# A change to a kernel

A Trainium2 kernel in raw Bass. Each change is traced through the code before it is run; then its result is given, and at the end why.

## The inputs

From the reference program:

~~~python
D_MODEL = 1024
BATCH = 1
SEQ = 512
DEPTH = 2
N_A_LAYERS = DEPTH // 2
N_B_LAYERS = DEPTH - N_A_LAYERS
EXPAND = 2
D_A = EXPAND * D_MODEL
POOL_WINDOWS = (2, 4, 8, 16)
N_POOL_GROUPS = len(POOL_WINDOWS)
POOL_GW = D_A // N_POOL_GROUPS
ATTN_PAIRS = ((128, 1), (512, 4), (2048, 16))
N_GROUPS = len(ATTN_PAIRS)
N_HEADS = 16
HEAD_DIM = D_MODEL // N_HEADS
D_B = N_HEADS * HEAD_DIM
BLK = 128
DN_ALPHA = (2 * DEPTH) ** 0.25
DN_BETA = (8 * DEPTH) ** -0.25
LN_EPS = 1e-5
NEG_INF = -1e30
DEPTH_2 = 1
MIX_W = 1024
CONV_K = 3
CONV_GROUPS = 8
HEAD_DIM_2 = 64
N_KV = 4
HPG = N_HEADS // N_KV
KV_W = N_KV * HEAD_DIM_2
L_CMP = 32
STRIDE_CMP = 16
CMP_HIDDEN = 128
L_SEL = 64
N_SEL_BLOCKS = 16
WINDOW = 512
Q_BLOCK = 16
CHUNK = 128
GM_GROUPS = 8
GM_GW = MIX_W // GM_GROUPS
N_BRANCH = 3
EPS = 1e-6
NEG = -1e30
A_OFF = 0
A_COLS = 4 * MIX_W
B_OFF = A_OFF + A_COLS
B_COLS = 2 * MIX_W + 6 * KV_W + 3 * N_HEADS
C_OFF = B_OFF + B_COLS
C_COLS = 3 * MIX_W
G_OFF = C_OFF + C_COLS
def setup_inputs(seed=0):
    out = dict(first_inputs(seed))
    for name, value in second_inputs(seed + 1).items():
        if name != "x":
            out[name + "_2"] = value
    for name, value in third_inputs(seed + 2).items():
        if name != "x":
            out[name + "_3"] = value
    return out
def setup_inputs(seed=0):
    import zlib
    import numpy as np
    out = dict(_drawn_inputs(seed))
    spreads = {}
    factors = {'norm2_w_3': 3.184}
    for name, (base, spread) in spreads.items():
        noise = np.random.default_rng([zlib.crc32(name.encode()), seed]).standard_normal(out[name].shape)
        drawn = base * np.exp(spread * noise) if base else spread * noise
        out[name] = __import__('jax').numpy.asarray(drawn.astype(out[name].dtype))
    for name, factor in factors.items():
        out[name] = (out[name] * factor).astype(out[name].dtype)
    return out
~~~

## The kernel

This version passes the check below. Parts that the changes do not touch are left out, as marked.

~~~python
import math
import numpy as np
import concourse.bass as bass
from concourse import mybir
from contextlib import ExitStack
F32 = mybir.dt.float32
F32R = mybir.dt.float32r
ACT = mybir.ActivationFunctionType
ALU = mybir.AluOpType
AX = mybir.AxisListType
P = 128
S = 512
D = 1024
KT = D // P
# ... lines 15 to 19 left out
RING = 8
NBANK = 4
N_CMP = 31
FT = 22
# ... lines 24 to 27 left out
LEVELS = 7
# ... lines 29 to 34 stand in the diff
    ("g_pre", 8), ("g_post", 8), ("c_2", 8), ("b_ada", 24), ("conv_w", 24), ("conv_b", 8),
# ... lines 36 to 42 left out
    at, out = 0, {}
# ... lines 44 to 51 left out
def hybrid_jobs():
    pre = [(n, i) for n in ("kc", "vc", "ks", "kw") for i in range(2)] + [("v", q) for q in range(4)]
    pre += [("q", 0), ("z", 0)]
    gates = early_gates()
    mods = [("mod", g) for g in range(MOD_FIRST, 12)]
    slots = []
    for p in range(KT):
        slots.append(("z", p) if p else gates.pop(0))
        slots.append(("q", p + 1) if p + 1 < KT else gates.pop(0))
# ... lines 61 to 68 stand in the diff
    for m in range(KT):
# ... lines 70 to 75 left out
            order += [("c", m // 2)]
# ... lines 77 to 83 stand in the diff
            return ctx.enter_context(nc.sbuf_tensor(name, [P, n], F32))
# ... lines 85 to 96 left out
        def sem(name):
            phase_sems.append(nc.alloc_semaphore(name=name))
            return phase_sems[-1]
        def lasting(name):
            return ctx.enter_context(nc.semaphore(name))
        arena = sb("arena", ARENA * S)
        arena_at = nc.sbuf_base - ARENA * S * 4
        rounded = {}
        def as_r(t0, n):
            if (t0, n) not in rounded:
                rounded[t0, n] = nc.alloc_sbuf_tensor_at(f"arena_r_{t0}_{n}", [P, n * S], F32R,
                                                         offset=arena_at + t0 * S * 4)
            return rounded[t0, n][:, 0:n * S]
        ring = sb("ring", RING * 1024)
        ring_at = nc.sbuf_base - RING * 1024 * 4
        par = sb("par", NPAR)
        con = sb("con", NCON)
        small = sb("small", 256)
# ... lines 115 to 120 stand in the diff
            return ring[:, s * 1024:(s + 1) * 1024].rearrange("p (b m) -> p b m", m=S)
        def tiles(t0, n):
            return arena[:, t0 * S:(t0 + n) * S].rearrange("p (k n) -> p k n", n=S)
# ... lines 124 to 130 left out
        w_in = [lasting(f"w_in{s}") for s in range(RING)]
        w_used = lasting("w_used")
# ... lines 133 to 141 left out
        ring_r = [nc.alloc_sbuf_tensor_at(f"ring_r{s}", [P, 1024], F32R, offset=ring_at + s * 4096)
                  for s in range(RING)]
# ... lines 144 to 147 left out
        def to_split(t0, n):
            for t in range(t0, t0 + n):
# ... lines 150 to 161 stand in the diff
            return ring_r[t % RING][:, 0:1024]
        def halve_tiles(pool, t0, n, by_act=()):
            highs = 0
            for t in range(t0, t0 + n):
                i = split_no[t]
                src = ring[:, t % RING * 1024:(t % RING + 1) * 1024]
# ... lines 168 to 170 left out
                else:
                    pool.wait_ge(w_in[t % RING], 16 * (t // RING + 1))
# ... lines 173 to 176 left out
                nc.gpsimd.tensor_tensor(lo_part(t), src, hi_part(t).bitcast(F32), ALU.subtract)
                pool.drain().then_inc(w_split, 1)
        def parts_of(t, width=P):
            return (w.rearrange("p (b m) -> p b m", m=width) for w in (hi_part(t), lo_part(t)))
        def three(out, w_hi, w_lo, a_hi, a_lo, start, stop):
# ... lines 182 to 188 stand in the diff
                bank_take(pe, bank)
# ... lines 190 to 198 stand in the diff
                pe.wait_ge(w_split, split_no[t] + 1)
                bank_take(pe, bank)
                parts.append((bank, *parts_of(t)))
            for k in range(KT):
                pe.wait_ge(lo_sem, k + 1)
                for i, (bank, w_hi, w_lo) in enumerate(parts):
# ... lines 205 to 217 left out
        def residual_norm(block, w0, per_out, a_hi, a_lo, a_sem, resid, z, h, h_hi, h_lo, sq0, scale_of,
# ... lines 219 to 236 left out
            def _(pe):
                for m in range(KT):
                    if m < begun:
# ... lines 240 to 242 left out
                        w_hi, w_lo = parts_of(w0)
# ... lines 244 to 268 left out
            def _(dve):
                for m in range(KT):
                    if m < begun:
# ... lines 272 to 275 left out
                        nc.vector.tensor_tensor(z[:, m], z[:, m], psum[:, m % 4], ALU.add).then_inc(bk_free[m % 4], 1)
                    else:
                        dve.wait_ge(w_used, tiles_used(m))
                        nc.vector.scalar_tensor_tensor(z[:, m], resid[:, m], ALPHA, psum[:, m % 4],
                                                       ALU.mult, ALU.add).then_inc(bk_free[m % 4], 1)
# ... lines 281 to 287 left out
                for k in range(KT):
                    nc.vector.tensor_tensor(z[:, k], z[:, k], psum[:, 4], ALU.subtract).then_inc(centred, 1)
                dve.drain().then_inc(bk_free[4], 1)
                dve.wait_ge(rooted_s, 1)
                def low(k):
# ... lines 293 to 295 left out
                    nc.vector.tensor_tensor(h_lo[k], h[:, k], h_hi[k].bitcast(F32),
                                            ALU.subtract).then_inc(h_lo_in, 1)
# ... lines 298 to 328 left out
        def mod_group(pe, t0, vec, bank):
            bank_take(pe, bank)
            for q in range(4):
                t = t0 + q
                pe.wait_ge(w_in[t % RING], 16 * (t // RING + 1))
# ... lines 334 to 337 left out
        def mod_row(act, t0, row, bank, row_in):
            act.wait_ge(w_used, t0 + 4)
            nc.scalar.activation(row, psum[:, bank], ACT.Copy).then_inc(bk_free[bank], 1)
# ... lines 341 to 358 left out
        def mod_out(dve, g, dst, n_vec, bias, bank, turned):
# ... lines 360 to 365 left out
            last.then_inc(bk_free[bank], 1)
        def first_block(block):
# ... lines 368 to 398 left out
            def _(sp):
                load_tiles(sp, 0, 1)
                for k in range(KT):
                    sp.dma_start(x_in[:, k], d["x_t"][k * P:(k + 1) * P]).then_inc(x_got[k], 16)
                load_tiles(sp, 1, RING - 1)
                sp.dma_start(con[:], d["con"]).then_inc(con_got, 16)
                sp.dma_start(par[:], d["par"]).then_inc(par_got, 16)
# ... lines 406 to 410 left out
            def _(pe):
                for t in range(C0):
                    tile_columns(pe, t, t % 4, x_hi, x_lo, lo_sem=x_lo_in if t == 0 else None)
# ... lines 414 to 440 left out
            def _(dve):
# ... lines 442 to 446 left out
                for k in range(KT):
                    dve.wait_ge(x_hi_in, k + 1)
                    nc.vector.tensor_tensor(x_lo[k], x_in[:, k], x_hi[k].bitcast(F32),
                                            ALU.subtract).then_inc(x_lo_in, 1)
                def low(o):
                    dve.wait_ge(p_hi_in, o + 1)
                    nc.vector.tensor_tensor(p_lo[o], pl[:, o], p_hi[o].bitcast(F32),
                                            ALU.subtract).then_inc(p_lo_in, 1)
# ... lines 455 to 485 left out
            def _(pe):
                for j in range(8):
                    t = C0 + j
                    pe.wait_ge(w_split, split_no[t] + 1)
                    w_hi, w_lo = parts_of(t)
# ... lines 491 to 539 left out
            def _(pe):
                for i in range(6):
                    g = i % 3
                    for q in range(4):
                        t = V0 + 4 * i + q
                        pe.wait_ge(w_split, split_no[t] + 1)
                        w_hi, w_lo = parts_of(t, S)
# ... lines 547 to 642 left out
            def _(pe):
# ... lines 644 to 660 left out
                def output_begin(m):
                    pe.wait_ge(w_split, split_no[O0 + m] + 1)
                    w_hi, w_lo = parts_of(O0 + m)
# ... lines 664 to 717 left out
            def _(dve):
# ... lines 719 to 747 left out
                def low(p):
                    dve.wait_ge(o_hi_in, p + 1)
                    nc.vector.tensor_tensor(o_lo[p], gated[:, p], o_hi[p].bitcast(F32),
                                            ALU.subtract).then_inc(o_lo_in, 1)
                def begun(m):
                    dve.wait_ge(w_used, O0 + m + 1)
                    nc.vector.scalar_tensor_tensor(z_b[:, m], h[:, m], ALPHA, psum[:, 1], ALU.mult,
                                                   ALU.add).then_inc(bk_free[1], 1)
# ... lines 756 to 829 left out
        def hybrid_block(block, squared, summed_k):
            T0 = w_at[0]
            pre, slots, post = hybrid_jobs()
            jobs = pre + slots + post
            at, t = {}, T0 + 8
            for job in jobs:
# ... lines 836 to 842 stand in the diff
            P0 = at[post[0]]
# ... lines 844 to 871 left out
            gates = arena[:, 58 * S + 124:58 * S + 316]
# ... lines 873 to 890 left out
            def _(sp):
                sp.dma_start(tiles(46, 1)[:, 0, 0:KT * 48], d["w_gl"]).then_inc(gl_w_in, 16)
                for i in range(2):
                    sp.dma_start(stack[i][:, 4], d["pos"][:, i * HS:(i + 1) * HS]).then_inc(pos_in, 16)
# ... lines 895 to 908 left out
            def _(pe):
# ... lines 910 to 922 left out
                for q in range(4):
                    w = at["v", q]
                    pe.wait_ge(w_split, split_no[w] + 1)
                    w_hi, w_lo = parts_of(w, S)
# ... lines 927 to 1028 left out
            def _(dve):
# ... lines 1030 to 1036 left out
                def low(k):
                    dve.wait_ge(h_hi_in, k + 1)
                    nc.vector.tensor_tensor(h_lo[k], h[:, k], h_hi[k].bitcast(F32),
                                            ALU.subtract).then_inc(h_lo_in, 1)
# ... lines 1041 to 1052 left out
                nc.vector.tensor_tensor(wgl_lo, wgl, wgl_hi.bitcast(F32), ALU.subtract).then_inc(wgl_lo_in, 1)
# ... lines 1054 to 1160 left out
            def _(act):
# ... lines 1162 to 1169 left out
                def evacuate(job):
                    kind, m = job
# ... lines 1172 to 1211 left out
                nc.scalar.activation(gates, psum[:, 3, 0:192], ACT.Copy).then_inc(bk_free[3], 1)
# ... lines 1213 to 1241 left out
            def _(dve):
                dve.wait_ge(rel_in, 32)
                def front(n):
# ... lines 1245 to 1254 left out
                    nc.vector.scalar_tensor_tensor(score[b][:, 0:N_CMP], cdist[:, N_CMP * i:N_CMP * (i + 1)],
                                                   slope, psum[:, 2, 0:N_CMP], ALU.mult,
                                                   ALU.add).then_inc(qk_free, 1)
# ... lines 1258 to 1260 left out
                    nc.vector.tensor_reduce(nmax[b][:, 1:3], score[b][:, 32:32 + 2 * w].rearrange(
                        "p (c w) -> p c w", c=2), axis=AX.X, op=ALU.max, negate=True).then_inc(max_done, 1)
# ... lines 1263 to 1277 left out
                def evacuate(job):
                    kind, m = job
# ... lines 1280 to 1292 left out
                def gate_conv(job):
                    kind, m = job
# ... lines 1295 to 1329 left out
            tab_got, ws_ready, g0_in = sem("p_tab_in"), sem("p_ws_ready"), sem("p_g0_in")
# ... lines 1331 to 1333 left out
            yn_hi, yn_lo = singles(70, KT), singles(24, KT)
# ... lines 1335 to 1342 stand in the diff
            sig2 = tiles(48, KT)
# ... lines 1344 to 1360 left out
            n_lo_in = sem("p_n_lo")
# ... lines 1362 to 1366 left out
            hn, n_hi, n_lo = tiles(8, KT), singles(16, KT), singles(24, KT)
# ... lines 1368 to 1379 stand in the diff
                    pe.wait_ge(o_sq, m + 1)
                    nc.tensor.matmul(psum[:, 7], mean_d, sqo[:, m % 2], start=(m == 0),
                                     stop=(m == KT - 1)).then_inc(o_sum, 1)
                def spatial(g):
                    b = 4 + g % 2
                    bank_take(pe, b)
                    nc.tensor.matmul(psum[:, b].rearrange("p (n i) -> p n i", i=P), ones,
                                     bs[:, g * P:(g + 1) * P].unsqueeze(1).to_broadcast([1, 4, P]),
                                     start=True, stop=False, skip_group_check=True)
                    for n in range(4):
                        last = nc.tensor.matmul(psum[:, b, n * P:(n + 1) * P], vt[:, n, g * P:(g + 1) * P],
                                                ws[:, g], start=False, stop=(n == 3), skip_group_check=True)
# ... lines 1392 to 1397 stand in the diff
                        one(job, yc_hi, yc_lo, yc_lo_in if m == 0 else None)
                    elif kind == "br1":
                        one(job, yn_hi, yn_lo, yn_lo_in if m == 0 else None)
                    elif kind == "gv":
                        q = m % 4
                        pe.wait_ge(w_split, split_no[at[job]] + 1)
                        w_hi, w_lo = parts_of(at[job], S)
                        for kk in range(2):
                            k = 2 * q + kk
                            for j in range(4):
# ... lines 1408 to 1411 left out
                                nc.tensor.matmul(psum[:, b], h_hi[k][:, cols_], w_hi[:, kk], start=(k == 0), stop=False)
# ... lines 1413 to 1419 stand in the diff
                            pe.wait_ge(gv_ready, 1)
                        spatial(m)
                        one(job, h_hi, h_lo)
                    elif kind == "br2":
# ... lines 1424 to 1436 left out
                for hd in range(KT):
# ... lines 1438 to 1445 left out
                    for t in range(2):
                        w = CT0 + 2 * hd + t
                        pe.wait_ge(w_split, split_no[w] + 1)
                        w_hi, w_lo = parts_of(w)
                        for k in range(KT):
                            if hd == 0 and t == 0:
                                pe.wait_ge(c_lo_in, k + 1)
                            last = three(psum[:, b, t * CTX:(t + 1) * CTX], w_hi[:, k], w_lo[:, k], ctx_hi[k],
                                         ctx_lo[k], k == 0, k == KT - 1)
                        last.then_inc(w_used, 1)
# ... lines 1456 to 1461 stand in the diff
                                                fill=0.0, base=0, channel_multiplier=-1)
                        pool.drain().then_inc(ws_ready, 1)
                    halve_tiles(pool, at[job], 1)
# ... lines 1465 to 1471 stand in the diff
                for k in range(KT):
# ... lines 1473 to 1477 left out
                    nc.scalar.activation(mg_hi[m], mg[:, m], ACT.Copy).then_inc(mg_hi_in, 1)
# ... lines 1479 to 1485 stand in the diff
                            act.wait_ge(w_used, at["br0", KT - 1] + 1)
                            act.dma_start(ln_bc, d["ln_bc"]).then_inc(tab_got, 16)
                            act.dma_start(arena[:, 36 * S:38 * S], d["w_s"]).then_inc(tab_got, 16)
                            act.dma_start(bs, d["b_s"]).then_inc(tab_got, 16)
                        if kind == "br2":
# ... lines 1491 to 1496 left out
                            if m == KT - 1:
                                high_m(m)
                                act.wait_ge(ctx_got, 16)
# ... lines 1500 to 1506 stand in the diff
                            act.dma_start(sig2[:, 0:EARLY_G2], gate_store[KT:KT + EARLY_G2].rearrange(
                                "k p n -> p k n")).then_inc(g2_got, 16)
                        if m % 4 == 3:
                            act.wait_ge(w_used, at[job] + 1)
                            for j in range(4):
                                b = 4 + j if m < 4 else j
                                nc.scalar.activation(vt[:, j, m // 4 * S:(m // 4 + 1) * S], psum[:, b],
# ... lines 1514 to 1520 stand in the diff
# ... lines 1521 to 1526 left out
# ... lines 1527 to 1533 stand in the diff
                            act.drain().then_inc(root_in, 1)
                    elif kind == "gz":
# ... lines 1536 to 1550 left out
                    else:
# ... lines 1552 to 1562 left out
                        if 2 <= m < 6:
                            for k in (2 * m - 4, 2 * m - 3):
                                act.wait_ge(c_scaled, k + 1)
                                nc.scalar.activation(ctx_hi[k], ctx_h[:, k], ACT.Identity, scale=a1c[:, k:k + 1],
                                                     bias=mod3[:, k, 1:2])
# ... lines 1568 to 1573 stand in the diff
                nc.scalar.activation(psum[:, 7], sto[:, 0], ACT.Exp, scale=-0.5).then_inc(o_root, 1)
# ... lines 1575 to 1598 left out
            def _(dve):
                def cut_low(lo, src, hi, hi_sem, lo_sem):
                    for k in range(KT):
                        dve.wait_ge(hi_sem, k + 1)
                        nc.vector.tensor_tensor(lo[k], src[:, k], hi[k].bitcast(F32),
                                                ALU.subtract).then_inc(lo_sem, 1)
# ... lines 1605 to 1623 left out
                for m in range(KT):
                    branch(("br1", m), sig1, g1_in, False)
                dve.wait_ge(gv_in, 1)
                for j in range(4):
                    for g in range(2):
                        nc.vector.bn_stats(stats[:, 12 * j + 6 * g:12 * j + 6 * g + 6], vt[:, j, g * S:(g + 1) * S])
                dve.drain()
# ... lines 1631 to 1649 stand in the diff
                    dve.wait_ge(yg_hi_in, m + 1)
                    nc.vector.tensor_tensor(yg_lo[m], yg[:, m], yg_hi[m].bitcast(F32),
                                            ALU.subtract).then_inc(yg_lo_in, 1)
# ... lines 1653 to 1664 left out
                def low_m(m):
                    dve.wait_ge(mg_hi_in, m + 1)
                    nc.vector.tensor_tensor(mg_lo[m], mg[:, m], mg_hi[m].bitcast(F32),
                                            ALU.subtract).then_inc(mg_lo_in, 1)
# ... lines 1669 to 1675 left out
                def low_ctx(k):
                    dve.wait_ge(c_hi_in, k + 1)
                    nc.vector.tensor_tensor(ctx_lo[k], ctx_h[:, k], ctx_hi[k].bitcast(F32),
                                            ALU.subtract).then_inc(c_lo_in, 1)
# ... lines 1680 to 1686 left out
                for k in range(KT):
# ... lines 1688 to 1690 left out
                    nc.vector.tensor_tensor(x[:, k], x[:, k], zo[:, k], ALU.add).then_inc(x_done, 1)
                def low_n(k):
                    dve.wait_ge(n_hi_in, k + 1)
                    nc.vector.tensor_tensor(n_lo[k], hn[:, k], n_hi[k].bitcast(F32), ALU.subtract).then_inc(n_lo_in, 1)
                dve.wait_ge(x_root, 1)
                for k in range(KT):
                    nc.vector.tensor_tensor(hn[:, k], x[:, k], psum[:, 6], ALU.mult).then_inc(x_scaled, 1)
# ... lines 1698 to 1700 left out
                low_n(KT - 1)
# ... lines 1702 to 1716 stand in the diff
            ctx_hi, ctx_lo, gates_c = context_tiles()
# ... lines 1718 to 1721 left out
            ones = arena[:, 77 * S + 256:77 * S + 512]
# ... lines 1723 to 1726 left out
# ... lines 1727 to 1732 stand in the diff
                halve_tiles(pool, T0, H0 - T0)
                halve_tiles(pool, END, 4)
            @block.vector
            def _(dve):
                nc.vector.memset(ones, 1.0)
# ... lines 1738 to 1746 left out
            def _(pe):
# ... lines 1748 to 1756 left out
                for g in range(2):
                    for q in range(4):
                        t = T0 + 4 * g + q
                        pe.wait_ge(w_split, split_no[t] + 1)
                        w_hi, w_lo = parts_of(t, S)
                        for kk in range(2):
                            k = 2 * q + kk
                            if g == 0:
                                pe.wait_ge(n_lo_in, k + 1)
# ... lines 1766 to 1780 left out
            def _(act):
# ... lines 1782 to 1804 left out
                def values(g):
                    act.wait_ge(w_used, T0 + 4 * g + 4)
                    for j in range(6):
# ... lines 1808 to 1810 left out
                        else:
# ... lines 1812 to 1817 stand in the diff
                        values(0)
# ... lines 1819 to 1871 left out
            PART = {"f": 0, "b": 1, "q": 2, "g": 3}
# ... lines 1873 to 1916 left out
                dve.drain().then_inc(head_done, 1)
# ... lines 1918 to 1933 stand in the diff
                        pe.wait_ge(w_split, split_no[t] + 1)
                        bank_take(pe, b)
                    w_hi, w_lo = parts_of(t)
                    for k in range(4 * half, 4 * half + 4):
                        last = three(psum[:, b], w_hi[:, k], w_lo[:, k], n_hi[k], n_lo[k], k == 0, k == KT - 1)
# ... lines 1939 to 1999 left out
            @block.scalar
# ... lines 2001 to 2007 stand in the diff
                    nc.scalar.activation(k_s[t][:, hd % 2], psum[:, t], ACT.Sigmoid,
# ... lines 2009 to 2011 left out
                def logs(hd):
# ... lines 2013 to 2023 stand in the diff
# ... lines 2024 to 2067 left out
                def tail_sigmoid(i):
                    act.wait_ge(w_used, END + 2 * i + 1)
# ... lines 2070 to 2118 left out
            def _(dve):
# ... lines 2120 to 2151 left out
                def diff(s):
# ... lines 2153 to 2160 left out
                    shape = [P, S // (2 * w), w]
# ... lines 2162 to 2168 left out
                def fill(s):
# ... lines 2170 to 2173 left out
                    lo, hi = halves(lev[(s + 1) % 3][:, 0], level)
# ... lines 2175 to 2180 left out
                def diagonal(s):
                    hd = s // NS
                    dve.wait_ge(sc_done, s - 2)
                    nc.vector.tensor_tensor(lev[(s + 1) % 3][:, 0], k_s[0][:, hd % 2], k_s[1][:, hd % 2],
                                            ALU.add).then_inc(lev_done, 1)
# ... lines 2186 to 2258 left out
        def recurrent_tail(block, mod, a2, head_done, out_done, b_in, y_hi_in, sig_b0, outputs, mean_square, squares,
# ... lines 2260 to 2263 left out
            n_hi, n_lo = singles(16, KT), singles(24, KT)
# ... lines 2265 to 2282 left out
            END = D0 + FT
            to_split(T0 + 4, END - T0 - 4)
            bank, turn = {}, {0: 0, 3: 0}
# ... lines 2286 to 2326 left out
            def _(pe):
# ... lines 2328 to 2330 left out
                def one(job):
                    kind, m = job
# ... lines 2333 to 2366 left out
            def _(act):
# ... lines 2368 to 2375 left out
                def sigmoid(job):
                    kind, m = job
# ... lines 2378 to 2418 left out
            def _(dve):
# ... lines 2420 to 2448 left out
                for m in range(KT):
# ... lines 2450 to 2474 left out
                    if m == KT - 1:
                        dve.drain()
                        dve.wait_ge(pe_taps_done, 1)
                        nc.vector.tensor_tensor(cv[:, m], cv[:, m], psum[:, tap_bank],
                                                ALU.add).then_inc(bk_free[tap_bank], 1)
# ... lines 2480 to 2483 left out
                for k in range(KT):
                    nc.vector.tensor_tensor(cv[:, k], cv[:, k], psum[:, 6], ALU.subtract).then_inc(centred, 1)
# ... lines 2486 to 2488 left out
                def low_c(k):
                    dve.wait_ge(c_hi_in, k + 1)
                    nc.vector.tensor_tensor(c_lo[k], cv[:, k], y_hi[k].bitcast(F32),
                                            ALU.subtract).then_inc(c_lo_in, 1)
# ... lines 2493 to 2509 left out
            def _(pe):
# ... lines 2511 to 2513 left out
                for m in range(KT):
                    tile_columns(pe, O0 + m, m % 4, m_hi, m_lo, lo_sem=mg_lo_in if m == 0 else None)
# ... lines 2516 to 2521 left out
            def _(dve):
                def low(m):
                    dve.wait_ge(mg_hi_in, m + 1)
                    nc.vector.tensor_tensor(m_lo[m], mg[:, m], m_hi[m].bitcast(F32),
                                            ALU.subtract).then_inc(mg_lo_in, 1)
# ... lines 2527 to 2540 left out
                for m in range(KT):
                    dve.wait_ge(w_used, O0 + m + 1)
                    nc.vector.scalar_tensor_tensor(x[:, m], psum[:, m % 4], mod[:, 16 + m, 0:1], x[:, m],
                                                   ALU.mult, ALU.add).then_inc(bk_free[m % 4], 1)
# ... lines 2545 to 2550 left out
                def low2(k):
                    dve.wait_ge(h_hi_in, k + 1)
                    nc.vector.tensor_tensor(h_lo[k], h2[:, k], h_hi[k].bitcast(F32),
                                            ALU.subtract).then_inc(h_lo_in, 1)
# ... lines 2555 to 2635 left out
            def _(dve):
# ... lines 2637 to 2658 left out
                def low(f):
                    dve.wait_ge(gt_hi_in, f + 1)
                    nc.vector.tensor_tensor(t_lo[f], gt[:, f], t_hi[f].bitcast(F32),
                                            ALU.subtract).then_inc(gt_lo_in, 1)
# ... lines 2663 to 2675 left out
            def _(pe):
                for m in range(KT):
                    bank_take(pe, m % 4)
                    for k in range(FT):
# ... lines 2680 to 2685 left out
                        w_hi, w_lo = parts_of(t)
# ... lines 2687 to 2696 left out
            def _(dve):
                for m in range(KT):
                    dve.wait_ge(w_used, D0 + -(-(m + 1) * FT // KT))
                    nc.vector.scalar_tensor_tensor(x[:, m], psum[:, m % 4], mod[:, 40 + m, 0:1], x[:, m],
                                                   ALU.mult, ALU.add).then_inc(bk_free[m % 4], 1)
# ... lines 2702 to 2736 left out
            def _(sp):
                for m in (0, 1, 5, 2, 3, 6, 4, 7):
                    if m < 5:
                        sp.wait_ge(o_ready, m + 1)
                    else:
                        sp.wait_ge(o_ready2, m - 4)
# ... lines 2743 to 2758 stand in the diff
    b = w.reshape(k // P, P, n // P, P).transpose(2, 0, 1, 3).reshape(-1, 8, P, P)
    return b.transpose(0, 2, 1, 3).reshape(-1, P, 1024)
def wide_blocks(w):
    k, n = w.shape
    b = w.reshape(k // (2 * P), 2, P, n // S, S).transpose(3, 0, 2, 1, 4)
    return b.reshape(-1, P, 1024)
# ... lines 2765 to 2773 left out
def host(inp):
# ... lines 2775 to 2779 left out
    mod = wide_blocks(a["w_mod_3"][0])
# ... lines 2781 to 2783 left out
        at = P * pr
# ... lines 2785 to 2789 left out
    ada = wide_blocks(a["w_ada_2"][0])
    out_b = blocks(a["w_out_b"][0])
# ... lines 2792 to 2794 left out
    b0 = 4 * D
# ... lines 2796 to 2801 stand in the diff
    kind = {"kc": blocks(w[:, kv:kv + 256]), "vc": blocks(w[:, kv + 256:kv + 512]),
            "ks": blocks(w[:, kv + 512:kv + 768]), "kw": blocks(halves_turned(w[:, kv + 1024:kv + 1280])),
            "v": wide_blocks(np.concatenate([w[:, kv + 768:kv + 1024], w[:, kv + 1280:kv + 1536]], axis=1)),
            "q": blocks(q_w), "z": blocks(z_w), "cb": blocks(w[:, 0:D]), "cg": blocks(w[:, D:2 * D]),
            "xin": blocks(w[:, 2 * D:3 * D]), "cz": blocks(w[:, 3 * D:4 * D]),
# ... lines 2807 to 2813 stand in the diff
                         for c, m in filter(None, pre + slots + post)]
    gl = w[:, kv + 1536 + D:c0]
# ... lines 2816 to 2828 left out
    for name, key in (("g_pre", "g_pre_2"), ("g_post", "g_post_2"), ("c_2", "c_2"),
                      ("b_ada", "b_ada_2"), ("conv_w", "conv_w_2"), ("conv_b", "conv_b_2")):
# ... lines 2831 to 2845 stand in the diff
    for name, key in (("b_mod", "b_mod_3"), ("norm1_w", "norm1_w_3"), ("gnorm_w", "hg_gnorm_w_3"),
# ... lines 2847 to 2893 left out
    (first, second, third), par, extra, a = host(inputs)
# ... lines 2895 to 2904 left out
~~~

## The check

Each version is built for the chip and then run in the instruction-level simulator with its race detector on. The run must end, and the outputs must be finite and agree with the reference within bounds. A version can fail by a data race, a semaphore race, a deadlock, NaN or inf, wrong values, a read of memory that it has not written, or a refusal by the build. The simulator fills memory that was never written with NaN and refuses most reads of bytes that still belong to an earlier tile.

## Change 1, to the kernel above

~~~diff
--- before.py
+++ after.py
@@ -29,6 +29,7 @@
 EARLY = 6
 MOD_FIRST = 8
 EARLY_G2 = 6
+HEAD_TILES = 32
 ARENA = 84
 PARAMS = [
     ("scale_a", 16), ("ln_g", 16), ("ln_b", 16),
@@ -61,8 +62,14 @@
         slots += [("cg", p), ("xin", p), gates.pop(0), ("cb", p), ("cz", p)]
         slots.append(gates.pop(0) if p % 2 else mods.pop(0))
     early = early_gates()
-    post = [(n, m) for n in ("g1", "br0", "br1", "gv", "u", "gz", "g2", "br2", "o")
+    work = [(n, m) for n in ("g1", "br0", "br1", "gv", "u", "gz", "g2", "br2", "o")
             for m in range(KT) if (n, m) not in early]
+    post = []
+    for i, job in enumerate(work):
+        done = sum(c == "park" for c, _ in post)
+        if done < min(HEAD_TILES, max(0, i - 3) * HEAD_TILES // (len(work) - 9)):
+            post.append(("park", done))
+        post.append(job)
     return pre, slots, post
 def tail_order():
     order = [("b", 0), ("a", 0), ("b", 1), ("a", 1)]
@@ -77,7 +84,7 @@
     return order + [("c", m) for m in range(3, KT)]
 def build(nc, d, out_t):
     weights = d["weights"]
-    n_tiles = weights.shape[0]
+    n_tiles = weights.shape[0] + 2 * HEAD_TILES
     ctx = ExitStack()
     with ctx:
         def sb(name, n):
@@ -115,6 +122,8 @@
         vecs = sb("vecs", 512)
         psum = ctx.enter_context(nc.psum_tensor("psum", [P, 8, S], F32))
         gate_store = nc.dram_tensor("gate_store", (KT + EARLY_G2, P, S), F32).ap()
+        half_store = nc.dram_tensor("half_store", (HEAD_TILES, 2, P, 1024), F32).ap()
+        halves_from = []
         def slot(s):
             return ring[:, s * 1024:(s + 1) * 1024].rearrange("p (b m) -> p b m", m=P)
         def wide(s):
@@ -150,12 +159,19 @@
                 split_no[t] = splits[0]
                 split_tiles[splits[0]] = t
                 splits[0] += 1
+        def stored_half(t):
+            return t - halves_from[0] if halves_from else -1
         def load_tiles(sp, t0, n):
             for t in range(t0, min(t0 + n, n_tiles)):
                 if t >= RING:
                     sp.wait_ge(w_used, t - RING + 1)
-                sp.dma_start(ring[:, t % RING * 1024:(t % RING + 1) * 1024],
-                             weights[t]).then_inc(w_in[t % RING], 16)
+                i = stored_half(t)
+                if 0 <= i < 2 * HEAD_TILES:
+                    sp.dma_start(lo_part(t).bitcast(F32), half_store[i // 2, i % 2]
+                                 ).then_inc(w_in[t % RING], 16)
+                else:
+                    sp.dma_start(ring[:, t % RING * 1024:(t % RING + 1) * 1024],
+                                 weights[t if i < 0 else t - 2 * HEAD_TILES]).then_inc(w_in[t % RING], 16)
         def hi_part(t):
             return as_r(HB + 2 * (split_no[t] % NHI), 2)
         def lo_part(t):
@@ -182,7 +198,7 @@
             nc.tensor.matmul(out, w_hi, a_hi, start=start, stop=False)
             nc.tensor.matmul(out, w_hi, a_lo, start=False, stop=False)
             return nc.tensor.matmul(out, w_lo, a_hi, start=False, stop=stop)
-        def tile_columns(pe, t, bank, hi, lo, k0=0, n_k=KT, lo_sem=None):
+        def tile_columns(pe, t, bank, hi, lo, k0=0, n_k=KT, lo_sem=None, kept=None):
             pe.wait_ge(w_split, split_no[t] + 1)
             w_hi, w_lo = parts_of(t)
             if k0 == 0:
@@ -190,9 +206,11 @@
             for k in range(KT):
                 if lo_sem is not None:
                     pe.wait_ge(lo_sem, k0 + k + 1)
+                if kept is not None and k == KT - 1:
+                    pe.wait_ge(*kept)
                 last = three(psum[:, bank], w_hi[:, k], w_lo[:, k], hi[k0 + k], lo[k0 + k],
                              k0 + k == 0, k0 + k == n_k - 1)
-            last.then_inc(w_used, 1)
+            last.then_inc(w_used, 1 if kept is None else 2)
         def tiles_together(pe, jobs, hi, lo, lo_sem):
             parts = []
             for t, bank in jobs:
@@ -836,7 +854,7 @@
                 if job is None:
                     continue
                 at[job] = t
-                if job[0] != "mod":
+                if job[0] not in ("mod", "park"):
                     to_split(t, 1)
                 t += 4 if job[0] == "mod" else 1
             END = t
@@ -1335,8 +1353,16 @@
             vt = arena[:, 62 * S:70 * S].rearrange("p (j n) -> p j n", j=4)
             ln_bc = arena[:, 32 * S:36 * S]
             bs = arena[0:1, 38 * S:40 * S]
-            ones = arena[0:1, 60 * S:60 * S + P]
-            stats = arena[:, 61 * S:61 * S + 64]
+            ones = vecs[0:1, 0:P]
+            stats = vecs[:, P:P + 64]
+            park_r = as_r(60, 2)
+            park_hi_in, park_lo_in, parked = sem("p_park_hi"), sem("p_park_lo"), sem("p_parked")
+            high_after, before = {}, []
+            for job in post:
+                if job[0] == "park":
+                    high_after.setdefault(before[-5 if len(before) >= 5 else 0], []).append(job[1])
+                else:
+                    before.append(job)
             yg = tiles(24, KT)
             yg_hi, yg_lo = singles(70, KT), singles(24, KT)
             zg = tiles(56, 2)
@@ -1368,12 +1394,15 @@
             sqx, stx = tiles(72, 2), tiles(76, 2)
             CT0 = END
             to_split(CT0, 2 * KT)
-            singles_post = [job for job in post if job[0] != "gv"]
+            singles_post = [job for job in post if job[0] not in ("gv", "park")]
             pbank = {job: (i + 1) % 4 for i, job in enumerate(singles_post)}
             @block.tensor
             def _(pe):
+                def kept(job):
+                    before = post[post.index(job) - 1]
+                    return (parked, 32 * (before[1] + 1)) if before[0] == "park" else None
                 def one(job, hi, lo, lo_sem=None):
-                    tile_columns(pe, at[job], pbank[job], hi, lo, lo_sem=lo_sem)
+                    tile_columns(pe, at[job], pbank[job], hi, lo, lo_sem=lo_sem, kept=kept(job))
                 def sum_z(m):
                     if m == 0:
                         bank_take(pe, 7)
@@ -1392,6 +1421,8 @@
                     last.then_inc(sp_done, 1)
                 for job in post[1:]:
                     kind, m = job
+                    if kind == "park":
+                        continue
                     if kind in ("g1", "u", "g2"):
                         one(job, h_hi, h_lo)
                     elif kind == "br0":
@@ -1413,7 +1444,9 @@
                                 nc.tensor.matmul(psum[:, b], h_lo[k][:, cols_], w_hi[:, kk], start=False, stop=False)
                                 last = nc.tensor.matmul(psum[:, b], h_hi[k][:, cols_], w_lo[:, kk], start=False,
                                                         stop=(k == KT - 1))
-                        last.then_inc(w_used, 1)
+                            if kk == 0 and kept(job) is not None:
+                                pe.wait_ge(*kept(job))
+                        last.then_inc(w_used, 1 if kept(job) is None else 2)
                     elif kind == "gz":
                         if m == 0:
                             pe.wait_ge(ws_ready, 1)
@@ -1456,6 +1489,14 @@
             @block.gpsimd
             def _(pool):
                 for job in post[NHI:]:
+                    if job[0] == "park":
+                        t = at[job]
+                        pool.wait_ge(park_hi_in, job[1] + 1)
+                        nc.gpsimd.tensor_tensor(lo_part(t), ring[:, t % RING * 1024:(t % RING + 1) * 1024],
+                                                park_r.bitcast(F32),
+                                                ALU.subtract)
+                        pool.drain().then_inc(park_lo_in, 1)
+                        continue
                     if job == ("u", 2):
                         pool.wait_ge(tab_got, 48)
                         nc.gpsimd.affine_select(out=ws, in_=ws, pattern=[[0, 8], [1, P]], compare_op=ALU.is_ge,
@@ -1465,7 +1506,16 @@
                 halve_tiles(pool, CT0, 2 * KT)
             @block.sync
             def _(sp):
-                load_tiles(sp, P0 + RING, END + 2 * KT - P0)
+                t = P0 + RING
+                for job in post:
+                    if job[0] == "park":
+                        p, j = at[job], job[1]
+                        load_tiles(sp, t, p + 6 - t)
+                        t = p + 6
+                        sp.wait_ge(park_lo_in, j + 1)
+                        sp.dma_start(half_store[j, 0], park_r.bitcast(F32)).then_inc(parked, 16)
+                        sp.dma_start(half_store[j, 1], lo_part(p).bitcast(F32)).then_inc(parked, 16)
+                load_tiles(sp, t, END + 2 * KT + RING - t)
             @block.scalar
             def _(act):
                 act.dma_start(sig0, gate_store[0:KT].rearrange("k p n -> p k n")).then_inc(g0_got, 16)
@@ -1479,7 +1529,14 @@
                 def high_g(m):
                     act.wait_ge(yg_raw, m + 1)
                     nc.scalar.activation(yg_hi[m], yg[:, m], ACT.Copy).then_inc(yg_hi_in, 1)
-                for job in post:
+                def high_park(j):
+                    t = at["park", j]
+                    act.wait_ge(w_in[t % RING], 16 * (t // RING + 1))
+                    if j:
+                        act.wait_ge(parked, 32 * j)
+                    nc.scalar.activation(park_r, ring[:, t % RING * 1024:(t % RING + 1) * 1024],
+                                         ACT.Copy).then_inc(park_hi_in, 1)
+                def take(job):
                     kind, m = job
                     if kind in ("br0", "br1", "br2"):
                         if job == ("br1", 0):
@@ -1500,7 +1557,7 @@
                                 act.wait_ge(w_used, at[job] + 1)
                                 for k in range(KT):
                                     nc.scalar.activation(sqc[:, k], ctx_h[:, k], ACT.Square).then_inc(c_sq, 1)
-                        continue
+                        return
                     if kind == "gv":
                         if m == 3:
                             act.wait_ge(br_done, 2 * KT)
@@ -1514,7 +1571,7 @@
                                                      ACT.Gelu_apprx_tanh).then_inc(bk_free[b], 1)
                             if m == 7:
                                 act.drain().then_inc(gv_in, 1)
-                        continue
+                        return
                     b = pbank[job]
                     act.wait_ge(w_used, at[job] + 1)
                     if kind == "g1":
@@ -1527,7 +1584,7 @@
                     elif kind == "u":
                         nc.scalar.activation(yg[:, m], psum[:, b], ACT.Gelu_apprx_tanh).then_inc(bk_free[b], 1)
                         act.drain().then_inc(u_in, 1)
-                        if m == 2:
+                        if m == 1:
                             act.wait_ge(var_in, 1)
                             nc.scalar.activation(stats[:, 56:60], stats[:, 48:56].rearrange(
                                 "p (j c) -> p j c", c=2)[:, :, 1], ACT.Sqrt, bias=ccol("eps"))
@@ -1568,6 +1625,11 @@
                                 nc.scalar.activation(ctx_h[:, k], ctx_h[:, k], ACT.Identity, scale=a1c[:, k:k + 1],
                                                      bias=mod3[:, k, 1:2])
                                 act.drain().then_inc(c_hi_in, 1)
+                for job in post:
+                    if job[0] != "park":
+                        take(job)
+                        for j in high_after.get(job, ()):
+                            high_park(j)
                 act.wait_ge(o_sum, KT)
                 nc.scalar.activation(sto[:, 0], psum[:, 7], ACT.Ln, bias=ccol("eps"))
                 act.drain()
@@ -1631,19 +1693,16 @@
                 for j in range(4):
                     nc.vector.bn_aggr(stats[:, 48 + 2 * j:50 + 2 * j], stats[:, 12 * j:12 * j + 12])
                 dve.drain().then_inc(var_in, 1)
+                dve.wait_ge(tab_got, 48)
+                for j in range(4):
+                    nc.vector.scalar_tensor_tensor(vt[:, j], vt[:, j], stats[:, 48 + 2 * j:49 + 2 * j],
+                                                   ln_bc[:, 0:D], ALU.subtract, ALU.mult)
                 dve.wait_ge(root_in, 1)
                 nc.vector.reciprocal(stats[:, 60:64], stats[:, 56:60])
                 dve.drain()
-                dve.wait_ge(tab_got, 48)
                 for j in range(4):
-                    nc.vector.tensor_scalar(vt[:, j], vt[:, j], stats[:, 48 + 2 * j:49 + 2 * j],
-                                            stats[:, 60 + j:61 + j], ALU.subtract, ALU.mult)
-                dve.drain()
-                for j in range(4):
-                    nc.vector.tensor_tensor(vt[:, j], vt[:, j], ln_bc[:, 0:D], ALU.mult)
-                dve.drain()
-                for j in range(4):
-                    nc.vector.tensor_tensor(vt[:, j], vt[:, j], ln_bc[:, D:2 * D], ALU.add)
+                    nc.vector.scalar_tensor_tensor(vt[:, j], vt[:, j], stats[:, 60 + j:61 + j],
+                                                   ln_bc[:, D:2 * D], ALU.mult, ALU.add)
                 nc.vector.memset(ones, 1.0)
                 dve.drain().then_inc(gv_ready, 1)
                 def low_g(m):
@@ -1702,15 +1761,16 @@
                 for b in (6, 7):
                     dve.sem_inc(bk_free[b], 1)
             w_at[0] = END + 2 * KT
-            return block, n_lo_in
+            return block, n_lo_in, parked
         def context_tiles():
             return ([as_r(48 + k // 2, 1)[:, k % 2 * CTX:(k % 2 + 1) * CTX] for k in range(KT)],
                     [as_r(52 + k // 2, 1)[:, k % 2 * CTX:(k % 2 + 1) * CTX] for k in range(KT)],
                     [tiles((44, 45, 46, 47, 56, 57, 58, 59)[hd], 1)[:, 0] for hd in range(KT)])
-        def recurrent_heads(block, hn, n_lo_in):
+        def recurrent_heads(block, n_lo_in, parked):
             T0 = w_at[0]
             H0 = T0 + 8
-            END = H0 + 32
+            END = H0 + 2 * HEAD_TILES
+            halves_from.append(H0)
             to_split(T0, H0 - T0)
             to_split(END, 4)
             n_hi, n_lo = singles(16, KT), singles(24, KT)
@@ -1727,6 +1787,7 @@
             sig_b0 = [tiles(t, 1)[:, 0] for t in (44, 48)]
             @block.sync
             def _(sp):
+                sp.wait_ge(parked, 32 * HEAD_TILES)
                 load_tiles(sp, T0 + RING, END - T0)
             @block.gpsimd
             def _(pool):
@@ -1812,6 +1873,7 @@
                             dst = vc[:, 4 * g:4 * g + 4, (j - 4) * P:(j - 3) * P]
                         nc.scalar.activation(dst, src, ACT.Copy).then_inc(bk_free[j], 1)
                 act.drain()
+                act.wait_ge(parked, 32 * HEAD_TILES)
                 act.dma_start(arena[:, 74 * S:74 * S + 6 * P], d["gla_mask"]).then_inc(mask_in, 16)
                 for i in range(KT + 2):
                     if i == 4:
@@ -1918,16 +1980,17 @@
             @block.tensor
             def _(pe):
                 def project_half(hd, part, half):
-                    t = H0 + 4 * hd + PART[part]
+                    t = H0 + 8 * hd + 2 * PART[part]
                     b = PART[part] % 2
                     if half == 0:
-                        pe.wait_ge(w_in[t % RING], 16 * (t // RING + 1))
+                        for u in (t, t + 1):
+                            pe.wait_ge(w_in[u % RING], 16 * (u // RING + 1))
                         bank_take(pe, b)
+                    w_hi, w_lo = (lo_part(u).rearrange("p (b m) -> p b m", m=P) for u in (t, t + 1))
                     for k in range(4 * half, 4 * half + 4):
-                        last = nc.tensor.matmul(psum[:, b], slot(t % RING)[:, k], hn[:, k], start=(k == 0),
-                                                stop=(k == KT - 1))
+                        last = three(psum[:, b], w_hi[:, k], w_lo[:, k], n_hi[k], n_lo[k], k == 0, k == KT - 1)
                     if half:
-                        last.then_inc(w_used, 1)
+                        last.then_inc(w_used, 2)
                 def tail_half(i, half):
                     t, b = END + i, (0, 1, 0, 0)[i]
                     if half == 0:
@@ -2001,7 +2064,7 @@
             def _(act):
                 def gates(hd, part):
                     t = PART[part]
-                    act.wait_ge(w_used, H0 + 4 * hd + t + 1)
+                    act.wait_ge(w_used, H0 + 8 * hd + 2 * t + 2)
                     if t == 0 and hd:
                         act.wait_ge(summed, hd)
                     nc.scalar.activation(lf[:, t], psum[:, t], ACT.Sigmoid)
@@ -2013,11 +2076,11 @@
                     act.wait_ge(clipped, hd + 1)
                     nc.scalar.activation(lf, lf, ACT.Ln).then_inc(logged, 1)
                 def query(hd):
-                    act.wait_ge(w_used, H0 + 4 * hd + 3)
+                    act.wait_ge(w_used, H0 + 8 * hd + 6)
                     nc.scalar.activation(q_s[:, hd % 2], psum[:, 0], ACT.Copy).then_inc(bk_free[0], 1)
                     act.drain().then_inc(q_in, 1)
                 def gate_silu(hd):
-                    act.wait_ge(w_used, H0 + 4 * hd + 4)
+                    act.wait_ge(w_used, H0 + 8 * hd + 8)
                     nc.scalar.activation(g_s[:, hd % 2], psum[:, 1], ACT.Silu).then_inc(bk_free[1], 1)
                     act.drain().then_inc(gate_in, 1)
                 def level_exp(s):
@@ -2743,16 +2806,15 @@
                     sp.dma_start(out_t[m * P:(m + 1) * P], x[:, m]).then_inc(stored, 16)
                 sp.wait_ge(stored, 16 * KT)
             w_at[0] = END
-        def recurrent_block(block, n_lo_in):
-            hn = tiles(8, KT)
+        def recurrent_block(block, n_lo_in, parked):
             mod = small[:, 88:184].rearrange("p (m i) -> p m i", i=2)
             a2 = small[:, 200:208]
-            last = recurrent_heads(block, hn, n_lo_in)
+            last = recurrent_heads(block, n_lo_in, parked)
             recurrent_tail(block, mod, a2, *last)
         block = next_block()
         norm_sems = first_block(block)
-        block, n_lo_in = hybrid_block(block, *norm_sems)
-        recurrent_block(block, n_lo_in)
+        block, n_lo_in, parked = hybrid_block(block, *norm_sems)
+        recurrent_block(block, n_lo_in, parked)
         stage.close()
 def blocks(w):
     k, n = w.shape
@@ -2796,6 +2858,8 @@
     c0 = b0 + 2 * D + 6 * 256 + 48
     g0 = c0 + 3 * D
     kv = b0 + D
+    heads = np.concatenate([a["w_in_3"][0][:, i * D + m * P:i * D + (m + 1) * P] for m in range(KT)
+                            for i in (1, 2, 0, 4)], axis=1)
     heads2 = [4 * (2 * (p // 4) + half) + p % 4 for p in range(KT) for half in range(2)]
     perm = np.concatenate([HD * n + np.arange(HD) for n in heads2])
     q_w, z_w = w[:, b0:b0 + D][:, perm], w[:, kv + 1536:kv + 1536 + D][:, perm]
@@ -2807,7 +2871,7 @@
             "g0": blocks(w[:, g0:g0 + D]), "g1": blocks(w[:, g0 + D:g0 + 2 * D]),
             "g2": blocks(w[:, g0 + 2 * D:g0 + 3 * D]), "br0": blocks(a["w_br_2"][0, 0]),
             "br1": blocks(a["w_br_2"][0, 1][perm]), "br2": blocks(a["w_br_2"][0, 2]),
-            "gv": wide_blocks(w[:, c0 + D:c0 + 2 * D]), "u": blocks(w[:, c0:c0 + D]),
+            "gv": wide_blocks(w[:, c0 + D:c0 + 2 * D]), "u": blocks(w[:, c0:c0 + D]), "park": blocks(heads),
             "gz": blocks(w[:, c0 + 2 * D:c0 + 3 * D]), "o": blocks(a["w_out_2"][0])}
     pre, slots, post = hybrid_jobs()
     ws = [ada[16:24]] + [mod[4 * m:4 * m + 4] if c == "mod" else kind[c][m:m + 1]
@@ -2831,15 +2895,13 @@
         par[name] = cols(a[key])
     w = a["w_in_3"][0]
     part = [w[:, i * D:(i + 1) * D] for i in range(9)]
-    heads = np.concatenate([part[i][:, m * P:(m + 1) * P] for m in range(KT) for i in (1, 2, 0, 4)],
-                           axis=1)
     gates = np.concatenate([part[i][:, m * P:(m + 1) * P] for m in range(KT) for i in (1, 2)], axis=1)
     up = a["w_up_3"][0]
     ff = FT * P
     kind = {"g": blocks(part[7]), "y": blocks(a["w_hg_out_3"][0]), "a": blocks(part[5]), "b": blocks(part[6]),
             "c": blocks(part[8])}
     mixed = np.concatenate([kind[c][m:m + 1] for c, m in tail_order()])
-    third = [blocks(gates), wide_blocks(part[3]), blocks(heads),
+    third = [blocks(gates), wide_blocks(part[3]),
              mixed, blocks(a["w_cv_out_3"][0]), blocks(a["w_out_3"][0]),
              np.stack([blocks(up[:, :ff]), blocks(up[:, ff:])], axis=1).reshape(-1, P, 1024), blocks(a["w_down_3"][0])]
     par["c_3"] = np.stack([cols(a["c_3"]), cols(a["c_ctx_3"])], axis=2).reshape(P, 16)
~~~

### Trace

1. Hunks in order.
- `HEAD_TILES = 32`.
- `hybrid_jobs`: inserts ("park", j) jobs into `post`.
- `n_tiles` grows by 64; new DRAM `half_store` (32, 2, P, 1024).
- `load_tiles`: tiles H0..H0+63 come from `half_store` into `lo_part(t)`; later ones from `weights[t - 64]`.
- `tile_columns`: `kept` wait before k = 7, `w_used` += 2.
- Park tiles are not split by `to_split`.
- `ones`, `stats` move to `vecs`; `park_r = as_r(60, 2)`; semaphores `park_hi_in`, `park_lo_in`, `parked`; `high_after`.
- PE: `kept(job)`, skips park, gv variant.
- Pool: lo half of a park tile, in place in its ring slot.
- SP: loads interleaved with two stores per park, both on `parked`.
- ACT: `high_park`, `take`; Sqrt moves from u 2 to u 1.
- DVE: layer norm of `vt` becomes two groups of `scalar_tensor_tensor`.
- `recurrent_heads`: END = H0 + 64, waits on `parked` 1024, projections through `three`, `w_used` counts doubled.
- Host: `heads` moves into "park".

2. Schedule. Some g2 jobs are early; the exact set is left out. `done` rises by at most one per `work` item, so two parks are never adjacent. The quota `max(0, i - 3) * 32 // (len(work) - 9)` is 0 for i ≤ 4 whenever len(work) > 41. With len(work) = 60, i = 5 gives 64 // 51 = 1 and i = 54 gives 32. All 32 parks are placed. `post[0]` is no park, and `kept` of `post[1]` is None. NHI is left out.

3. Tile counts. `weights` keeps its length: 32 tiles leave `third` and enter `post`. Ring indices gain 64 from H0 on, so `weights[t - 64]` at t = H0 + 64 is `weights[H0]`, the first `mixed` tile. `stored_half` is evaluated while tracing. The hybrid SP loop loads up to END + 16 + 7 = T0 + 7, below H0 = T0 + 8, while `halves_from` is empty. The first stored half is T0 + RING = H0, behind `sp.wait_ge(parked, 32 * HEAD_TILES)`. Indices agree.

4. `w_used`. Does it ever count a park slot free too early? Park j sits at tile p, the next job at p + 1. That job waits `parked >= 32*(j+1)` before its last k, then adds 2, taking `w_used` from p to p + 2. Reload of slot p is tile p + 8, which waits `w_used >= p + 1`, met by that increment, after both stores. Waits `at[job] + 1` on non-park jobs match exact values. A wait of p + 1 is passed over by a single +2 increment, so only one increment meets it.

5. `parked`. Can different increments meet a wait? The Trainium skill, DMA: Bandwidth & Descriptors, warns that DMAs in flight on one semaphore fill each other's counts. Waits are at multiples of 32, covering both stores of a pair. Pair j+1 is issued after `park_lo_in >= j + 2`, which follows `park_hi_in >= j + 2`, which follows `act.wait_ge(parked, 32 * (j+1))`. Pair j has landed before pair j+1 starts, so 32(j+1) means pairs 0..j only. The same wait guards the rewrite of `park_r` against the store and, through `park_lo_in`, against Pool's read.

6. Deadlock? For park j, SP first loads to p + 5, needing `w_used >= p - 2`, i.e. tiles through p − 3 used. If p − 2 is park j−1, tile p − 3 is an ordinary job, and its `kept` concerns an earlier pair, already issued. `high_park(j)` runs after `take` of the job five ordinary jobs back and needs `w_in` of p, i.e. `w_used >= p - 7`. Pool runs in `post` order and its park step needs only `park_hi_in`. PE's job at p + 1 needs `w_split` from Pool, which comes after the park step. Each dependency points backwards; no cycle appears in the printed lines. The Sqrt at u 1 waits `var_in`, which DVE raises after `gv_in` from ACT at gv 7, earlier in ACT's order.

7. Operand legality of the new DMAs. `park_r.bitcast(F32)` to F32 `half_store`, and `half_store` to `lo_part(t).bitcast(F32)`: dtypes match, so no cast on the SP queue. `half_store[j]` is written for all j before its reads. The reads of tiles H0.. use the `ring_r` name that the load wrote. Matmul reads float32r bytes written by a DMA through an F32 view; the Trainium skill does not say whether that is refused. `vecs` is [P, 512]; columns 0..191 are used. Its other users are left out, as are earlier users of arena tiles 60–61. `zg` is 56–57, `vt` 62–69, `sig2` 48–55: none overlap `park_r`.

8. DVE normalisation, first group. `bn_aggr` writes `stats[:, 48..56]`, then `dve.drain().then_inc(var_in, 1)`. The four `scalar_tensor_tensor` read `vt[:, j]`, `stats[:, 48 + 2j]` and `ln_bc[:, 0:D]` after that drain and after `tab_got >= 48`. ACT's Sqrt reads `stats[:, 48:56]` and writes 56..60, disjoint from DVE's writes. Arithmetic: (v − mean)·g, then ·rstd + b, equal to the old ((v − mean)·rstd)·g + b.

9. Second group. Does it read `vt[:, j]` before the first group's writes are complete? Between them stand `dve.wait_ge(root_in, 1)`, `reciprocal`, and `dve.drain()`. The Trainium skill, PSUM — Partial Sum Buffer, states that a drain waits for the engine to go fully idle. That drain orders both `vt` writes and `stats[:, 60:64]` before the second group. The two removed drains separated groups that no longer exist. Within a group j = 0..3 touch disjoint `vt[:, j]`. The closing `dve.drain().then_inc(gv_ready, 1)` covers `vt` and `ones`.

10. Recurrent heads. Tile t = H0 + 8·hd + 2·PART. For hd 0, part f: t = H0, halves `half_store[0, 0]` (hi) and `[0, 1]` (lo), i.e. park 0, head block 0, column group 1. For hd 7, part g: t = H0 + 62, `half_store[31]`. Both slots are waited on; `w_used` reaches H0 + 2, +4, +6, +8 after f, b, q, g, matching `gates` (2t + 2), `query` (6) and `gate_silu` (8), given the projection order implied by the old counts 1, 2, 3, 4. Reload of t + 8 and t + 9 waits t + 1 and t + 2, both met by the +2. `n_hi`, `n_lo` are waited on by PE earlier, `pe.wait_ge(n_lo_in, k + 1)`. The heads now read tiles 16–31 where they read 8–15; whether the heads phase reuses 16–31 is left out, though `tail_half` reads them still later, so they remain live.

11. `act.wait_ge(parked, 1024)` in the heads block is already met, since PE's last `kept` waited on it. `parked` is handed on together with the same `block`; `n_lo_in` is handed on the same way and by the same `sem`.

12. Weighing. No printed line gives a certain fault. The riskiest new access is the in-place split in ring slot p with its store, closed by `pe.wait_ge(*kept)` before the +2 and by `act.wait_ge(parked, 32 * j)`. Open points lie in lines left out: other users of `vecs` and tiles 60–61, and float32r operands filled by DMA. The forecast is a pass.

Verdict before the run: it passes the check (chance of passing: 66 in 100).

### Result

The version passed the check. It also gave the right result on a Trainium2 chip.

## Why change 1 passed

A near version read memory that it had not written, or went out of bounds:

~~~text
RuntimeError: Attempt to read data for sbuf tensor ring_r5_54 (id: 17) accessed memory that's potentially conflicting with
  - ring (line 91, 
~~~

From that version to this one:

~~~diff
--- before.py
+++ after.py
@@ -160,15 +160,17 @@
                 split_tiles[splits[0]] = t
                 splits[0] += 1
-        def tile_source(t):
-            if not halves_from or t < halves_from[0]:
-                return weights[t]
-            i = t - halves_from[0]
-            return half_store[i // 2, i % 2] if i < 2 * HEAD_TILES else weights[t - 2 * HEAD_TILES]
+        def stored_half(t):
+            return t - halves_from[0] if halves_from else -1
         def load_tiles(sp, t0, n):
             for t in range(t0, min(t0 + n, n_tiles)):
                 if t >= RING:
                     sp.wait_ge(w_used, t - RING + 1)
-                sp.dma_start(ring[:, t % RING * 1024:(t % RING + 1) * 1024],
-                             tile_source(t)).then_inc(w_in[t % RING], 16)
+                i = stored_half(t)
+                if 0 <= i < 2 * HEAD_TILES:
+                    sp.dma_start(lo_part(t).bitcast(F32), half_store[i // 2, i % 2]
+                                 ).then_inc(w_in[t % RING], 16)
+                else:
+                    sp.dma_start(ring[:, t % RING * 1024:(t % RING + 1) * 1024],
+                                 weights[t if i < 0 else t - 2 * HEAD_TILES]).then_inc(w_in[t % RING], 16)
         def hi_part(t):
             return as_r(HB + 2 * (split_no[t] % NHI), 2)
~~~

The ring has two names over the same bytes: the F32 tensor `ring` and the eight F32R tensors `ring_r[s]` placed at `ring_at + s * 4096`. The heads' `project_half` now builds both weight operands as `lo_part(u).rearrange(...)`, which is `ring_r[t % RING]`. For ordinary tiles Pool writes `lo_part(t)` in `halve_tiles` before PE reads it, so the read finds bytes written under its own name. Tiles H0..H0+63 get no Pool step: the load is their only writer.

The passing line is `sp.dma_start(lo_part(t).bitcast(F32), half_store[i // 2, i % 2])`. It writes under `ring_r`, and the bitcast keeps both sides F32, so it is no cast; the Trainium skill, DMA: Bandwidth & Descriptors, ties casting DMAs to the GpSimd queue.

The near version loaded those halves into `ring[:, t % RING * 1024:...]`. Its message reports a read of `ring_r5_54` conflicting with `ring`. The reading instruction is not named; it is likely a `three` matmul of `project_half` on slot 5. The rule comes from the check and the message: most reads are refused while the bytes belong to another tensor. Both names cover the same addresses, so harm on a chip is not shown; no chip run of the near version is given. Slot reuse for park tiles is held by `pe.wait_ge(*kept)` before the increment of 2.

The trace in hindsight. Step 7 decided it: "use the `ring_r` name that the load wrote", the line the near version lacked. Steps 4 and 5 closed slot reuse and `parked`. Step 2 used an assumed len(work) = 60; steps 2 and 6 rested on unprinted NHI and `early_gates`; step 7 on unseen users of `vecs` and tiles 60–61; step 10 on inferred projection order and tiles 16–31. The pass settles these for the check, and the chip run gave right values with float32r operands filled by DMA through an F32 view.

To carry over. When a change makes a reader take a buffer under an aliased name (here `project_half` through `lo_part`), check that the last writer uses the same tensor name as the reader, and that a bitcast keeps an SP-queue DMA free of a dtype cast.
